# A change to a kernel

A Trainium2 kernel in raw Bass. Each change is traced through the code before it is run; then its result is given, and at the end why.

## The inputs

From the reference program:

~~~python
D_MODEL = 1024
BATCH = 1
SEQ = 128
DEPTH = 2
DEC_BATCH = 1
DEC_SEQ = 512
PAST_LEN = 256
GRID_W = 64
HEAD_DIM = 64
N_Q_HEADS = 8
N_KV_HEADS = 2
GQA_GROUP = N_Q_HEADS // N_KV_HEADS
ATTN_WIDTH = N_Q_HEADS * HEAD_DIM
KV_WIDTH = N_KV_HEADS * HEAD_DIM
CONV_WIDTH = D_MODEL // 2
CONV_K = 3
POOL_WIDTH = D_MODEL // 2
POOL_WINDOWS = (2, 4, 8, 16)
POOL_GROUP = POOL_WIDTH // len(POOL_WINDOWS)
MIX_WIDTH = CONV_WIDTH + ATTN_WIDTH
EVEN_IN = 3 * CONV_WIDTH + ATTN_WIDTH + 2 * KV_WIDTH
ODD_IN = ATTN_WIDTH + 2 * KV_WIDTH + POOL_WIDTH
EVEN_SPLITS = (CONV_WIDTH, 2 * CONV_WIDTH, 3 * CONV_WIDTH, 3 * CONV_WIDTH + ATTN_WIDTH, 3 * CONV_WIDTH + ATTN_WIDTH + KV_WIDTH)
ODD_SPLITS = (ATTN_WIDTH, ATTN_WIDTH + KV_WIDTH, ATTN_WIDTH + 2 * KV_WIDTH)
Q_BLOCK = 128
WINDOW = 128
D_FF = 2816
N_EXPERTS = 8
TOP_K = 2
D_FF_EXPERT = 1024
ROPE_THETA = 10000.0
EPS = 1e-6
N_EVEN = (DEPTH + 1) // 2
N_ODD = DEPTH // 2
kernel_name = 'hybrid_flow_prefix_trunk'
~~~

The reference program's inputs, by name, type and shape:

~~~text
x_prompt: float32 [1, 128, 1024]
x_sample: float32 [1, 512, 1024]
cache_k: float32 [1, 2, 2, 256, 64]
cache_v: float32 [1, 2, 2, 256, 64]
c: float32 [1, 1024]
c_ctx: float32 [1024]
norm1: float32 [2, 1024]
norm2: float32 [2, 1024]
w_mod: float32 [2, 1024, 6144]
b_mod: float32 [2, 6144]
ev_w_in: float32 [1, 1024, 2304]
ev_conv: float32 [1, 3, 512]
ev_q_norm: float32 [1, 64]
ev_k_norm: float32 [1, 64]
ev_w_out: float32 [1, 1024, 1024]
od_w_in: float32 [1, 1024, 1280]
od_q_norm: float32 [1, 64]
od_k_norm: float32 [1, 64]
od_sink: float32 [1, 8]
od_pool_w: float32 [1, 4, 128, 128]
od_pool_scale: float32 [1, 512]
od_w_out: float32 [1, 1024, 1024]
ffn_w1: float32 [1, 1024, 2816]
ffn_w3: float32 [1, 1024, 2816]
ffn_w2: float32 [1, 2816, 1024]
moe_router: float32 [1, 1024, 8]
moe_router_b: float32 [1, 8]
moe_w1: float32 [1, 8, 1024, 1024]
moe_w3: float32 [1, 8, 1024, 1024]
moe_w2: float32 [1, 8, 1024, 1024]
~~~

## The kernel

This version passes the check below. Parts that the changes do not touch are left out, as marked.

~~~python
from contextlib import ExitStack
import concourse.bass as bass
from concourse import mybir
F32 = mybir.dt.float32
F32R = mybir.dt.float32r
I32 = mybir.dt.int32
ALU = mybir.AluOpType
ACT = mybir.ActivationFunctionType
AX = mybir.AxisListType.X
P = 128
D = 1024
KT = D // P
LAT, CTX = 512, 128
TOK = LAT + CTX
# ... lines 15 to 17 left out
HD = 64
SCALE = HD ** -0.5
EPS = 1e-6
# ... lines 21 to 26 stand in the diff
MAX_ITEMS = NE + 2 * TOK // (CAP + 1)
ROOM = MAX_ITEMS + 1
FFN_PARTS = (8, 8, 6)
# ... lines 30 to 34 left out
UNITS = 10
# ... lines 36 to 38 left out
S_OUT = (9, 52)
S_FFN = 13
S_MOE = 56
T_IN = (0, 134)
T_ATT = (18, 144)
T_OUT = (58, 184)
T_FFN = 66
# ... lines 46 to 56 left out
M_VAR = (2, 14)
M_LOGIT, M_RANK, M_MOE = 20, 21, 22
# ... lines 59 to 65 stand in the diff
_ROUTE = [("router", KT * NE), ("upper", P), ("desc", NE), ("thr", NCAND), ("cand", NCAND),
          ("u24", NCAND * NCAND), ("jidx", ROOM * NCAND)]
def offsets(table):
    out, at = {}, 0
# ... lines 70 to 73 left out
KEPT, NKEPT = offsets(_KEPT)
MIXER, NMIXER = offsets(_MIXER)
ROUTE, NROUTE = offsets(_ROUTE)
# ... lines 77 to 88 left out
def attn_tiles(layer, u):
# ... lines 90 to 92 left out
    for t in range((PAST + LAT) // P):
        b = t - PAST // P
        if layer == 0 or b < 0:
            out.append((t, 0, 4, {}))
        else:
# ... lines 98 to 104 stand in the diff
        def sem(name):
            return ctx.enter_context(nc.semaphore(name))
        xT = sb("xT", [P, KT, TOK])
# ... lines 108 to 118 stand in the diff
            at, full = KEPT[name]
            return kept[:, at + a:at + (full if n is None else a + n)]
        def tA(c, n=TOK):
# ... lines 122 to 127 stand in the diff
            with ExitStack() as r2:
                mix_hi = sb("mix_hi", [P, KT, TOK], F32R, r2)
                mix_lo = sb("mix_lo", [P, KT, TOK], F32R, r2)
# ... lines 131 to 133 left out
            with ExitStack() as r2:
                fh_hi = sb("fh_hi", [P, 8, TOK], F32R, r2)
                fh_lo = sb("fh_lo", [P, 8, TOK], F32R, r2)
# ... lines 137 to 150 left out
        with ExitStack() as r:
# ... lines 152 to 158 left out
            ident_r = sb("ident_r", [P, P], F32R, r)
            den_row = sb("den_row", [P, 2, P], F32, r)
# ... lines 161 to 170 left out
        selT = sb("selT", [P, 2, TOK], F32R)
        sb("region3_rest", [P, NMIXER - CAP - TT * CAP - 2 * TOK])
        def mx(name, a=0, n=None):
            at, full = MIXER[name]
            return mixer[:, at + a:at + (full if n is None else a + n)]
        def ro(name, a=0, n=None):
            at, full = ROUTE[name]
# ... lines 178 to 180 left out
        rowmax_r = sb("rowmax_r", [P, 2, 4], F32R)
# ... lines 182 to 185 left out
        sink8 = sb("sink8", [P, 8])
        sinkcur = sb("sinkcur", [P, 2, 4])
# ... lines 188 to 200 stand in the diff
        sq_ready, sq_used, scaled, h_hi_done, h_ready = (sem(n) for n in ("sq_ready", "sq_used", "scaled", "h_hi_done", "h_ready"))
        prod_hi, prod_lo = sem("prod_hi"), sem("prod_lo")
        zsq_ready, zn_ready, rotated, k_hi_done = sem("zsq_ready"), sem("zn_ready"), sem("rotated"), sem("k_hi_done")
        pooled, pool_hi, pads_zero = sem("pooled"), sem("pool_hi"), sem("pads_zero")
        pool_step, cached_ready, keys_ready, q_hi_done, q_lo_done, max_ready, max_turned, max_in, sink_in = (sem(n) for n in (
            "pool_step", "cached_ready", "keys_ready", "q_hi_done", "q_lo_done", "max_ready", "max_turned", "max_in", "sink_in"))
        scores_done, exp_done, values_done, inverse_done, out_hi_done, out_kept = (sem(n) for n in (
            "scores_done", "exp_done", "values_done", "inverse_done", "out_hi_done", "out_kept"))
        kv_out, y_out = sem("kv_out"), sem("y_out")
        rw_hi_done, rw_ready, gap_ready, gap_exp, mask_ready, routed = (
            sem(n) for n in ("rw_hi_done", "rw_ready", "gap_ready", "gap_exp", "mask_ready", "routed"))
# ... lines 212 to 226 left out
        def half(n, it=0, step=0):
            return n // 2 + it * (step // 2)
        def taken(eng, t, it=0, step=0):
# ... lines 230 to 233 left out
        def norm_row(j):
            return q[:, j - 1] if j else k[:]
# ... lines 236 to 259 left out
        def head(u, i):
            g = u % 2
            return slice(4 * g, 4 * g + 4) if u >= CTX_UNITS else bass.ds(i + (4 * g + u // 2), 1)
        def key_step(l, u, k=0):
            return STEPS * l + (6 * u + k if u <= CTX_UNITS else 6 * CTX_UNITS + u - CTX_UNITS + k)
# ... lines 265 to 273 stand in the diff
                    sp.wait_ge(w_lo_done, i * 2 + (c - 1))
                    sp.dma_start(raw[c][:], ws_d[bass.ds(i * 2 + c, 1)].rearrange("a p (k n) -> (a p) k n", k=8)
                                 ).then_inc(slab_in[c], 16)
            n_items = items(sp)
            with sp.If(n_items > NE):
                with sp.Fori(NE, n_items) as j:
                    e = sp.value_load(item_no[0:1, bass.ds(j, 1)], min_val=0, max_val=NE - 1)
                    for c2 in range(ITEM_SLABS // 2):
                        for c in range(2):
                            sp.wait_ge(w_lo_done, j * ITEM_SLABS + (S_MOE + 2 * c2 + c - 1))
                            sp.dma_start(raw[c][:], ws_d[bass.ds(e * ITEM_SLABS + (S_MOE + 2 * c2 + c), 1)].rearrange(
                                "a p (k n) -> (a p) k n", k=8)).then_inc(slab_in[c], 16)
            for c in range(2):
                sp.wait_ge(w_lo_done, n_items * ITEM_SLABS + (S_MOE - 1 + c))
                sp.dma_start(raw[c][:], ws_d[S_MOE + c].rearrange("p (k n) -> p k n", k=8)).then_inc(slab_in[c], 16)
            for c in range(2):
                sp.wait_ge(tile_free[c], n_items * (ITEM_TILES // 2) + T_ITEM // 2)
            sp.dma_start(y_d, xT[:]).then_inc(y_out, 16)
            sp.wait_ge(y_out, 16)
# ... lines 293 to 300 stand in the diff
                ins.then_inc(pool_step, 1)
# ... lines 302 to 310 stand in the diff
                pool.wait_ge(tile_done, T_ATT[l])
# ... lines 312 to 327 left out
                G.tensor_copy(ident_r[:], ident).then_inc(cached_ready, 1)
                pool.wait_ge(cached_ready, l + 1)
                def unit(u, nu, i):
                    n = UNITS * l + u + 1
                    pool.wait_ge(po_free, i * 2 + (O_ATT[l] + u + 1))
                    pool.wait_ge(out_kept, i * 2 + ((UNITS + 2) * l + u + 2))
                    G.tensor_copy(unit_mix(mix_hi, u, i), blocks(att_out(u))).then_inc(out_hi_done, 1)
                    pool.wait_ge(out_hi_done, i * 2 + n)
                    G.tensor_tensor(unit_mix(mix_lo, u, i), blocks(att_out(u)), unit_mix(mix_hi, u, i).bitcast(F32), ALU.subtract
                                    ).then_inc(out_kept, 1)
# ... lines 338 to 344 stand in the diff
            pool.dma_start(iota[:], iota_d).then_inc(iota_in, 16)
# ... lines 346 to 360 stand in the diff
                return pp[t % 2]
            def three(out, a_hi, a_lo, b_hi, b_lo, first, last, n):
                for x, y, f in ((a_hi, b_hi, first), (a_hi, b_lo, False), (a_lo, b_hi, False)):
                    end = last and x is a_lo
# ... lines 365 to 371 stand in the diff
                    for kt in range(kk):
                        pe.wait_ge(h_ready, ready + kt + 1)
                        for c in range(2):
                            w = (slice(None), kt, slice(c * P, c * P + P))
                            ins = three(outs[c], w_hi[s % 2][w], w_lo[s % 2][w], b_hi[:, kt], b_lo[:, kt], kt == 0, kt == kk - 1, n)
                            if kt == kk - 1:
                                ins.then_inc(tile_done, 1)
                    return
                for c in range(2):
                    out = tile_slot(t + c, it, tstep)
                    if c == 0:
                        pe.wait_ge(w_hi_done, it * sstep + (s + 1))
                        pe.wait_ge(w_lo_done, it * sstep + (s + 1))
                    for kt in range(kk):
# ... lines 386 to 393 stand in the diff
            def norm(n):
                use_pm(M_NORM[n])
                for kt in range(KT):
                    pe.wait_ge(sq_ready, KT * n + kt + 1)
                    for lo, hi in ((0, HALF), (HALF, TOK)):
                        last = mm(pm[:, at_bank(lo, hi)], ones, tA(kt % 2)[:, lo:hi], start=kt == 0, stop=kt == KT - 1)
                    last.then_inc(sq_used if kt < KT - 1 else pm_done, 1)
# ... lines 401 to 412 stand in the diff
                if l == 1:
                    for g in range(4):
                        pe.wait_ge(pooled, g + 1)
                        use_pm(M_POOL + g)
                        for a, b, x in pieces:
                            at = a + (8 if x == 0 else CTX0 - LAT)
# ... lines 419 to 427 left out
                for j in range(5):
                    pe.wait_ge(zsq_ready, 5 * l + j + 1)
                    use_pm(M_VAR[l] + j)
                    for lo, hi in ((0, HALF), (HALF, TOK)):
                        last = mm(pm[:, at_bank(lo, hi)], mx("blk"), tA(j % 2)[:, lo:hi], start=True, stop=True)
                    last.then_inc(pm_done, 1)
# ... lines 434 to 446 stand in the diff
                    out, at = tile_slot(T_ATT[l] + 4 * u + b, i, 8), 0
                    for k0, n, mask in attn_blocks(l, u)[b]:
                        last = mm(out[:, at:at + n], qA[u % 2][:, b * P:(b + 1) * P], keysA[u % 2][:, k0:k0 + n],
# ... lines 450 to 454 left out
                def turn_max(u, i):
                    pe.wait_ge(max_ready, i * 2 + (UNITS * l + u + 1))
# ... lines 457 to 463 stand in the diff
                    x = key_step(l, u, k)
                    at, keys = slice(b0 * P, b1 * P), slice(t * P, (t + 1) * P)
# ... lines 466 to 468 left out
                    if k == 0:
                        pe.wait_ge(q_lo_done, i * 2 + (UNITS * l + u + 1))
                    mm(bank[:, at], keysA[u % 2][:, keys], qA[u % 2][:, at], start=True, stop=False)
                    if k == 0:
                        pe.wait_ge(max_in, i * 2 + (UNITS * l + u + 1))
# ... lines 474 to 477 left out
                def values(u, k, i):
# ... lines 479 to 481 left out
                    if k == 0:
# ... lines 483 to 489 stand in the diff
                       ).then_inc(values_done, 1)
# ... lines 491 to 506 left out
            def project_out(l):
                pe.wait_ge(out_kept, (UNITS + 2) * (l + 1))
                if l == 0:
                    pe.wait_ge(prod_lo, P_FFN)
                else:
# ... lines 512 to 537 stand in the diff
                use_pm(M_LOGIT)
# ... lines 539 to 561 left out
            def experts():
# ... lines 563 to 570 left out
                def slots(j):
                    if isinstance(j, int):
                        pe.wait_ge(pm_free, M_MOE)
# ... lines 574 to 580 stand in the diff
                    for sl in range(2):
                        for t in range(TT):
                            last = mm(po[:, sl:sl + 1], onehot[:, t, sl * P:(sl + 1) * P].bitcast(F32),
# ... lines 584 to 591 left out
                with pe.Fori(0, n_items) as j:
# ... lines 593 to 633 left out
                    for d in range(KT):
                        out = tile_slot(T + COMBINE_AT + d, j, ITEM_TILES)
                        for sl in range(2):
                            for y in (y_hi, y_lo):
                                for lo, hi in ((0, HALF), (HALF, TOK)):
                                    last = mm(out[:, at_bank(lo, hi)], y[:, sl, d * P:(d + 1) * P], selT[:, sl, lo:hi],
# ... lines 640 to 649 stand in the diff
            attention(0)
            project_out(0)
            norm(1)
# ... lines 653 to 662 left out
        def _(act):
            A = nc.scalar.activation
# ... lines 665 to 669 left out
            def norm(n):
                l, second = divmod(n, 2)
                if n == 0:
                    act.wait_ge(x_in, 16)
                for kt in range(KT):
                    if n:
                        taken(act, (T_OUT[0], T_IN[1] - KT, T_OUT[1])[n - 1] + kt)
                    if kt >= 2:
                        act.wait_ge(sq_used, (KT - 1) * n + kt - 1)
                    A(tA(kt % 2), xT[:, kt], ACT.Square, scale=D ** -0.5).then_inc(sq_ready, 1)
                act.wait_ge(pm_done, M_NORM[n] + 1)
                A(two(tB(0)), banks(pm), ACT.Sqrt, bias=eps[:]).then_inc(pm_free, 1)
                for kt in range(KT):
                    act.wait_ge(scaled, KT * n + kt + 1)
                    for x, (a, b) in enumerate(((0, LAT), (LAT, TOK))):
                        last = A(h_hi[:, kt, a:b], tA(kt % 2)[:, a:b], ACT.Identity, bias=modv[:, NMOD * l + 24 * second + kt, x:x + 1])
                    last.then_inc(h_hi_done, 1)
# ... lines 687 to 689 left out
            def project_in(l):
# ... lines 691 to 708 left out
                else:
                    act.wait_ge(pads_zero, 2)
                    for n in range(2):
                        hi(s + 1)
                        for c in range(2):
# ... lines 714 to 717 left out
                            for a, b, x in pieces:
                                at = a + (8 if x == 0 else CTX0 - LAT)
# ... lines 720 to 722 left out
            def qk_norm(l):
# ... lines 724 to 736 left out
                for j in range(5):
# ... lines 738 to 744 left out
                    if j == 2:
                        act.wait_ge(rotated, 5 * l + 1)
                        for g in range(2):
                            rows, _ = unit_rows(g)
                            A(keysA[g][rows, PAST:KEYS], k[rows], ACT.Copy).then_inc(k_hi_done, 1)
                            last = A(keysB[g][0:HD, PAST:KEYS], k[rows], ACT.Copy)
                        last.then_inc(keys_ready, 1)
                act.dma_start(newk_d[l], k[:, LAT:TOK]).then_inc(kv_out, 16)
                act.dma_start(newv_d[l], v[:, LAT:TOK]).then_inc(kv_out, 16)
            def attention(l):
                act.wait_ge(rotated, 5 * l + 5)
                def q_hi(u, i):
                    for half_rows in (slice(0, HD), slice(HD, P)):
                        A(blocks(qA[u % 2][half_rows]), unit_q(u, i), ACT.Copy).then_inc(q_hi_done, 1)
# ... lines 759 to 765 stand in the diff
                        for b in range(parts):
                            at = slice(b * 512 // parts, (b + 1) * 512 // parts)
# ... lines 768 to 806 left out
            def routing():
# ... lines 808 to 810 left out
                for n in range(0, 2 * TT, 2):
                    act.wait_ge(tile_done, T_TOK + n + 1)
                    dst = (tok_hi if n < TT else tok_lo)[:, n % TT]
                    A(dst, pp[n % 2][:, :], ACT.Copy).then_inc(tile_free[n % 2], 1)
                act.wait_ge(gap_ready, 1)
                A(rc[:, 5, 0:TT], rc[:, 4, 0:TT], ACT.Exp).then_inc(gap_exp, 1)
            def experts():
                n_items = items(act)
                def hi_item(c, j, done, i=0):
                    act.wait_ge(slab_in[c % 2], j * (8 * ITEM_SLABS) + i * 16 + 16 * ((S_MOE + c) // 2 + 1))
                    act.wait_ge(tile_done, done)
                    A(w_hi[c % 2][:], raw[c % 2][:], ACT.Copy).then_inc(w_hi_done, 1)
                def slots(j):
# ... lines 824 to 830 stand in the diff
                with act.Fori(0, n_items) as j:
                    t = T_ITEM
                    with act.Fori(0, 4) as i:
                        for c in range(2):
                            act.wait_ge(tile_done, j * ITEM_TILES + i * 4 + (t + c + 1))
                            A(tA(c, CAP), pp[(t + c) % 2][:, 0:CAP], ACT.Silu).then_inc(tile_free[(t + c) % 2], 1)
                        hi_item(2, j, j * ITEM_TILES + i * 4 + (t + 2), i)
                        for c in range(2):
                            act.wait_ge(tile_free[c], j * (ITEM_TILES // 2) + i * 2 + ((t + 2) // 2 + 1))
                            A(e_hi[:, bass.ds(i * 2 + c, 1)], tB(c, CAP).unsqueeze(1), ACT.Copy).then_inc(prod_hi, 1)
# ... lines 841 to 846 left out
                        hi_item(10 + n, j, j * ITEM_TILES + (t + OUT_AT[n] + 2))
# ... lines 848 to 854 stand in the diff
            qk_norm(0)
# ... lines 856 to 868 left out
            experts()
# ... lines 870 to 876 stand in the diff
                dve.wait_ge(dve_step, steps[0])
# ... lines 878 to 892 stand in the diff
                dve.wait_ge(pm_free, M_NORM[n] + 1)
                step(V.reciprocal(tB(0), tB(0)))
                def scale(kt):
                    if kt >= 2:
                        dve.wait_ge(h_ready, KT * n + kt - 1)
                    for x, (a, b) in enumerate(((0, LAT), (LAT, TOK))):
                        last = V.scalar_tensor_tensor(tA(kt % 2)[:, a:b], xT[:, kt, a:b], gainA[:, kt, x:x + 1], tB(0)[:, a:b],
                                                      ALU.mult, ALU.mult)
                    last.then_inc(scaled, 1)
                scale(0)
                for kt in range(KT):
                    if kt < KT - 1:
                        scale(kt + 1)
                    dve.wait_ge(h_hi_done, KT * n + kt + 1)
                    for x, (a, b) in enumerate(((0, LAT), (LAT, TOK))):
                        last = V.scalar_tensor_tensor(h_lo[:, kt, a:b], tA(kt % 2)[:, a:b], modv[:, sh + kt, x:x + 1],
                                                      h_hi[:, kt, a:b].bitcast(F32), ALU.add, ALU.subtract)
# ... lines 910 to 922 stand in the diff
                    w = [kp("conv", 4 * x + g, 1) for x in range(3)]
                    step(V.tensor_scalar(y, u, w[1], None, ALU.mult))
# ... lines 925 to 928 left out
                    V.tensor_tensor(two(tB(c)), banks(pp[(t + c) % 2]), two(y), ALU.mult).then_inc(tile_free[(t + c) % 2], 1)
# ... lines 930 to 951 left out
            def pool_lo(g):
                dve.wait_ge(pool_hi, g + 1)
                V.scalar_tensor_tensor(two(mix_lo[:, 4 + g]), banks(pm), kp("pscale", g, 1), two(mix_hi[:, 4 + g].bitcast(F32)),
                                       ALU.mult, ALU.subtract).then_inc(pm_free, 1)
# ... lines 956 to 961 stand in the diff
                    return
                step(V.memset(tmpB[:], 0.0))
                V.memset(tA(0, PADW), 0.0).then_inc(pads_zero, 1)
                V.memset(tA(1, PADW), 0.0).then_inc(pads_zero, 1)
# ... lines 966 to 972 left out
            def qk_norm(l):
                dve.wait_ge(mixer_in, 16)
                for j in range(5):
                    z, r = norm_row(j), tB(j % 2)
                    dve.wait_ge(pm_free, M_VAR[l] + j + 1)
# ... lines 978 to 984 stand in the diff
                    if j == 3:
# ... lines 986 to 990 left out
            def attention(l):
# ... lines 992 to 997 left out
                def maxima(u, i):
# ... lines 999 to 1008 left out
                    for sink, to in ((kp("sink"), None), (sink8, 1)):
                        col = sink[:, head(u, i)]
                        if u < CTX_UNITS:
                            col = col.to_broadcast([P, 4])
# ... lines 1013 to 1032 left out
            def add_tile(t, d, gate, it=0, tstep=0, dyn=None):
                dve.wait_ge(tile_done, it * tstep + (t + 1))
                for a, b, x in pieces:
                    last = V.scalar_tensor_tensor(xT[:, d, a:b], pp[t % 2][:, at_bank(a, b)], modv[:, gate + d, x:x + 1], xT[:, d, a:b],
# ... lines 1037 to 1053 stand in the diff
                            V.tensor_tensor(two(tB(c)), banks(pp[(t + c) % 2]), two(tA(c)), ALU.mult).then_inc(tile_free[(t + c) % 2], 1)
                        for c in range(2):
# ... lines 1056 to 1067 stand in the diff
                def row(i):
                    return rt[:, i].rearrange("p (t e) -> p t e", e=NE)
                def col(i):
# ... lines 1071 to 1133 left out
            def experts():
# ... lines 1135 to 1151 left out
                with dve.Fori(0, n_items) as j:
                    t = T_ITEM
                    slots(j + 1)
                    with dve.Fori(0, 4) as i:
# ... lines 1156 to 1161 left out
                        for c in range(2):
                            dve.wait_ge(prod_hi, j * 8 + i * 2 + (P_MOE + c + 1))
                            at = (slice(None), bass.ds(i * 2 + c, 1))
# ... lines 1165 to 1169 left out
                    def outputs(n):
                        for sl in range(2):
                            dve.wait_ge(yhi_done, j * 8 + (2 * n + sl + 1))
                            at = (slice(None), sl, slice(n * SLAB, (n + 1) * SLAB))
# ... lines 1174 to 1187 left out
                    for d in range(KT):
                        add_tile(t + COMBINE_AT + d, d, NMOD + 40, j, ITEM_TILES)
            V.memset(eps[:], EPS).then_inc(eps_set, 1)
# ... lines 1191 to 1213 stand in the diff
    import numpy as np
    f = np.float32
    eye = np.eye(P, dtype=f)
    rot = np.zeros((P, P), f)
# ... lines 1218 to 1247 left out
def lay_out(x):
# ... lines 1249 to 1251 left out
    def columns(a):
        return np.ascontiguousarray(a.reshape(-1, P).T)
    def slabs(w, order=None):
        kk, n = w.shape
# ... lines 1256 to 1268 left out
    at = 0
    for hidden in FFN_PARTS:
# ... lines 1271 to 1276 left out
    parts.append(slabs(np.concatenate([oo[heads], oo[512:]])))
    for e in range(NE):
# ... lines 1279 to 1285 stand in the diff
        return np.concatenate([a[0], a[0]])[:, None]
    def rows(a):
        return np.broadcast_to(a.reshape(1, -1), (P, a.size))
    kc = x["cache_k"][0].transpose(0, 1, 3, 2).reshape(2, P, PAST).transpose(1, 0, 2).reshape(P, -1)
# ... lines 1290 to 1296 stand in the diff
        "poolw": x["od_pool_w"][0].transpose(1, 0, 2).reshape(P, -1),
        "router": x["moe_router"][0].reshape(KT, P, NE).transpose(1, 0, 2).reshape(P, -1),
    }
    data.update(consts)
# ... lines 1301 to 1307 stand in the diff
    from concourse.bass_utils import run_bass_kernel_spmd
    given = {n: np.asarray(a) for n, a in inputs.items()}
    nc = bacc.Bacc("TRN2", target_bir_lowering=False, num_devices=1)
    arrays, args = {}, []
    for name, a in lay_out(given).items():
        a = np.ascontiguousarray(a)
        arrays[f"in_{name}"] = a
        args.append(nc.dram_tensor(f"in_{name}", a.shape, mybir.dt.from_np(a.dtype), kind="ExternalInput").ap())
    for name, shape in (("out_y", (P, KT, TOK)), ("out_k", (2, P, CTX)), ("out_v", (2, P, CTX))):
        args.append(nc.dram_tensor(name, shape, F32, kind="ExternalOutput").ap())
# ... lines 1318 to 1323 left out
~~~

## The check

Each version is built for the chip and then run in the instruction-level simulator with its race detector on. The run must end, and the outputs must be finite and agree with the reference within bounds. A version can fail by a data race, a semaphore race, a deadlock, NaN or inf, wrong values, a read of memory that it has not written, or a refusal by the build. The simulator fills memory that was never written with NaN and refuses most reads of bytes that still belong to an earlier tile.

## Change 1, to the kernel above

~~~diff
--- before.py
+++ after.py
@@ -21,6 +21,7 @@
 NMOD = 6 * D // P
 SLAB = 256
 NE = 8
+MOD_FIRST = 16
 CAP = 256
 ROUNDS = -(-TOK // CAP)
 NCAND = ROUNDS * NE
@@ -59,7 +60,7 @@
 O_ROT = (0, 15)
 O_ATT = (5, 20)
 P_CONV, P_FFN, P_MOE = 0, 4, 26
-_KEPT = [("bmod", 2 * NMOD), ("norm1", 2 * KT), ("norm2", 2 * KT), ("cond", 2 * KT), ("conv", 12),
+_KEPT = [("bmod", 2 * NMOD), ("norm1", 2 * KT), ("norm2", 2 * KT), ("conv", 12),
          ("pscale", 4), ("gain", 4), ("sink", 8), ("rbias", NE), ("edge", 64), ("ident", P), ("ones", P)]
 _MIXER = [("kc", 2 * PAST), ("vc", 2 * PAST), ("poolw", 4 * P), ("rot", P), ("blk", P), ("mprev", P),
           ("mnext", P), ("cos", LAT), ("sin", LAT)]
@@ -98,7 +99,7 @@
             masks = {b + o: m for o, m in ((-1, 0), (1, 1)) if 0 <= b + o < 4}
             out.append((t, max(b - 1, 0), min(b + 2, 4), masks))
     return out
-def build(nc, xT_d, kept_d, mixer_d, route_d, iota_d, wmod_d, ws_d, y_d, newk_d, newv_d):
+def build(nc, xT_d, kept_d, mixer_d, route_d, iota_d, cond_d, wmod_d, ws_d, y_d, newk_d, newv_d):
     with ExitStack() as ctx:
         def sb(name, shape, dt=F32, scope=ctx):
             return scope.enter_context(nc.sbuf_tensor(name, shape, dt))
@@ -108,11 +109,11 @@
         raw = [sb(f"raw{i}", [P, 8, SLAB]) for i in range(2)]
         w_hi = [sb(f"w_hi{i}", [P, 8, SLAB], F32R) for i in range(2)]
         w_lo = [sb(f"w_lo{i}", [P, 8, SLAB], F32R) for i in range(2)]
-        modraw = [sb(f"modraw{i}", [P, 8, P]) for i in range(4)]
+        modraw = [sb(f"modraw{i}", [P, D]) for i in range(2)]
         kept = sb("kept", [P, NKEPT])
         modv = sb("modv", [P, 2 * NMOD, 2])
         gainA = sb("gainA", [P, KT, 2])
-        scond = sb("scond", [P, KT, 2])
+        scond = sb("scond", [P, 2, D])
         tmpA = sb("tmpA", [P, 2 * PADW])
         tmpB = sb("tmpB", [P, 2 * PADW])
         def kp(name, a=0, n=None):
@@ -122,6 +123,10 @@
             return tmpA[:, c * PADW:c * PADW + n]
         def tB(c, n=TOK):
             return tmpB[:, c * PADW:c * PADW + n]
+        with ExitStack() as r:
+            mod_first = [sb("mod_first0", [P, 8, D], F32, r)]
+            with ExitStack() as r2:
+                mod_first.append(sb("mod_first1", [P, 8, D], F32, r2))
         with ExitStack() as r:
             h_hi = sb("h_hi", [P, KT, TOK], F32R, r)
             h_lo = sb("h_lo", [P, KT, TOK], F32R, r)
@@ -188,13 +193,15 @@
         eps = sb("eps", [P, 1])
         pp = [ctx.enter_context(nc.psum_tensor(f"pp{i}", [P, 1024], F32)) for i in range(2)]
         pm = ctx.enter_context(nc.psum_tensor("pm", [P, 1024], F32))
-        po = ctx.enter_context(nc.psum_tensor("po", [P, 512], F32))
-        pmod = ctx.enter_context(nc.psum_tensor("pmod", [P, 512], F32))
+        popr = ctx.enter_context(nc.psum_tensor("popr", [P, 1024], F32))
+        po, prow = popr[:, 0:512], popr[:, 512:1024]
+        mod_prod = popr
         kept_in, x_in, mixer_in, route_in, iota_in = (sem(n) for n in ("kept_in", "x_in", "mixer_in", "route_in", "iota_in"))
         slab_in = [sem(f"slab_in{i}") for i in range(2)]
-        mod_in = [sem(f"mod_in{i}") for i in range(4)]
+        mod_in = [sem(f"mod_in{i}") for i in range(2)]
         w_hi_done, w_lo_done = sem("w_hi_done"), sem("w_lo_done")
-        cond_ready, mod_used, mod_kept = sem("cond_ready"), sem("mod_used"), sem("mod_kept")
+        mod_first_in = [sem(f"mod_first_in{i}") for i in range(4)]
+        cond_in, cond_ready, mod_used, mod_kept = (sem(n) for n in ("cond_in", "cond_ready", "mod_used", "mod_kept"))
         tile_done = sem("tile_done")
         tile_free = [sem(f"tile_free{i}") for i in range(2)]
         pm_done, pm_free, po_done, po_free = sem("pm_done"), sem("pm_free"), sem("po_done"), sem("po_free")
@@ -265,9 +272,14 @@
         @block.sync
         def _(sp):
             sp.dma_start(kept[:], kept_d).then_inc(kept_in, 16)
+            sp.dma_start(scond[:], cond_d).then_inc(cond_in, 16)
+            for b in range(4):
+                sp.dma_start(mod_first[b // 2][:, 4 * (b % 2):4 * (b % 2) + 4], wmod_d[4 * b:4 * b + 4].rearrange("t p k -> p t k")
+                             ).then_inc(mod_first_in[b], 16)
+                if b == 0:
+                    sp.dma_start(xT[:], xT_d).then_inc(x_in, 16)
             for c in range(2):
                 sp.dma_start(raw[c][:], ws_d[c].rearrange("p (k n) -> p k n", k=8)).then_inc(slab_in[c], 16)
-            sp.dma_start(xT[:], xT_d).then_inc(x_in, 16)
             sp.dma_start(mixer[:], mixer_d).then_inc(mixer_in, 16)
             with sp.Fori(1, (S_MOE + ITEM_SLABS * NE) // 2) as i:
                 for c in range(2):
@@ -293,8 +305,8 @@
             sp.wait_ge(kv_out, 64)
         @block.gpsimd
         def _(pool):
-            for c in range(4):
-                pool.dma_start(modraw[c][:], wmod_d[c].rearrange("p (k n) -> p k n", k=8)).then_inc(mod_in[c], 16)
+            for c in range(2):
+                pool.dma_start(modraw[c][:], wmod_d[MOD_FIRST + c]).then_inc(mod_in[c], 16)
             steps = [0]
             def alone(ins):
                 steps[0] += 1
@@ -302,9 +314,9 @@
                 pool.wait_ge(pool_step, steps[0])
             def load_mods(a, b):
                 with pool.Fori(a, b) as i:
-                    for c in range(4):
-                        pool.wait_ge(mod_used, i * 4 + (c - 3))
-                        pool.dma_start(modraw[c][:], wmod_d[bass.ds(i * 4 + c, 1)].rearrange("a p (k n) -> (a p) k n", k=8)
+                    for c in range(2):
+                        pool.wait_ge(mod_used, i * 4 + 2 * (MOD_FIRST + c - 1))
+                        pool.dma_start(modraw[c][:], wmod_d[bass.ds(i * 2 + (MOD_FIRST + c), 1)].rearrange("a p k -> (a p) k")
                                        ).then_inc(mod_in[c], 16)
             def attention(l):
                 G = nc.gpsimd
@@ -338,7 +350,7 @@
                 units(pool, unit)
             load_mods(1, 9)
             attention(0)
-            load_mods(9, 2 * NMOD // 4)
+            load_mods(9, (2 * NMOD - MOD_FIRST) // 2)
             attention(1)
             pool.wait_ge(tile_done, T_OUT[1] + 8)
             pool.dma_start(route[:], route_d).then_inc(route_in, 16)
@@ -346,15 +358,6 @@
         @block.tensor
         def _(pe):
             mm = nc.tensor.matmul
-            def mods(n0, count, it=0, step=0):
-                for c in range(count):
-                    n = n0 + c
-                    pe.wait_ge(mod_in[n % 4], 16 * (n // 4 + 1) + it * (16 * step // 4))
-                    col = it * (2 * step) + 2 * (n - (NMOD if n >= NMOD - 4 else 0))
-                    for kt in range(KT):
-                        last = mm(pmod[:, bass.ds(col, 2)], modraw[n % 4][:, kt, :], scond[:, kt, :],
-                                  start=kt == 0, stop=kt == KT - 1)
-                    last.then_inc(mod_used, 1)
             def tile_slot(t, it, step):
                 if t >= 2 or step:
                     pe.wait_ge(tile_free[t % 2], half(t, it, step))
@@ -365,7 +368,7 @@
                     for lo, hi in ((0, HALF), (HALF, TOK)) if n == TOK else ((0, n),):
                         ins = mm(out[:, at_bank(lo, hi)], x, y[:, lo:hi], start=f, stop=end)
                 return ins
-            def slab(s, t, b_hi, b_lo, n=TOK, kk=KT, it=0, sstep=0, tstep=0, ready=None, mod=None, each=1, mstep=0):
+            def slab(s, t, b_hi, b_lo, n=TOK, kk=KT, it=0, sstep=0, tstep=0, ready=None):
                 if ready is not None:
                     outs = [tile_slot(t + c, it, tstep) for c in range(2)]
                     pe.wait_ge(w_lo_done, s + 1)
@@ -386,8 +389,6 @@
                         w = (slice(None), kt, slice(c * P, c * P + P))
                         ins = three(out, w_hi[s % 2][w], w_lo[s % 2][w], b_hi[:, kt], b_lo[:, kt], kt == 0, kt == kk - 1, n)
                     ins.then_inc(tile_done, 1)
-                    if mod is not None:
-                        mods(mod + c * each, each, it, mstep)
             def use_pm(m):
                 if not (isinstance(m, int) and m == 0):
                     pe.wait_ge(pm_free, m)
@@ -401,12 +402,9 @@
             def project_in(l):
                 s, t = S_IN[l], T_IN[l]
                 slab(s, t, h_hi, h_lo, ready=KT * 2 * l)
-                if l == 0:
-                    pe.wait_ge(mod_kept, 1)
                 with pe.Fori(0, (4, 2)[l]) as i:
                     for c in range(2):
-                        slab(s + 1 + c, t + 2 + 2 * c, h_hi, h_lo, it=i, sstep=2, tstep=4,
-                             mod=16 + 2 * c if l == 0 else None, mstep=4)
+                        slab(s + 1 + c, t + 2 + 2 * c, h_hi, h_lo, it=i, sstep=2, tstep=4)
             def qk_norm(l):
                 if l == 0:
                     pe.wait_ge(mixer_in, 16)
@@ -434,13 +432,11 @@
                     pe.wait_ge(zn_ready, 5 * l + j + 1)
                     if O_ROT[l] + j:
                         pe.wait_ge(po_free, O_ROT[l] + j)
-                    mm(po[:], mx("rot"), norm_row(j)[:, 0:LAT], start=True, stop=True).then_inc(po_done, 1)
+                    mm(po, mx("rot"), norm_row(j)[:, 0:LAT], start=True, stop=True).then_inc(po_done, 1)
             def attention(l):
                 pe.wait_ge(cached_ready, l + 1)
                 pe.wait_ge(keys_ready, 2 * l + 2)
                 pe.wait_ge(pm_free, M_VAR[l] + 5)
-                if l == 0:
-                    pe.wait_ge(mod_kept, 2)
                 def max_scores(u, b, i):
                     if b == 0:
                         pe.wait_ge(q_hi_done, i * 4 + 2 * (UNITS * l + u + 1))
@@ -457,7 +453,7 @@
                     if l or u:
                         pe.wait_ge(max_in, i * 2 + (UNITS * l + u))
                     for b in range(4):
-                        last = mm(pmod[0:1, b * P:(b + 1) * P], rowmax_r[:, u % 2, b:b + 1], ident_r[:], start=True, stop=True)
+                        last = mm(prow[0:1, b * P:(b + 1) * P], rowmax_r[:, u % 2, b:b + 1], ident_r[:], start=True, stop=True)
                     last.then_inc(max_turned, 1)
                 def scores(u, k, i):
                     t, b0, b1, masks = attn_tiles(l, u)[k]
@@ -483,7 +479,7 @@
                         pe.wait_ge(po_free, i * 2 + (O_ATT[l] + u))
                         if l == 1:
                             pe.wait_ge(sink_in, i * 2 + (u + 1))
-                            mm(po[:], den_row[HD:HD + 1, u % 2], tA(u % 2, 512)[HD:HD + 1], start=True, stop=False)
+                            mm(po, den_row[HD:HD + 1, u % 2], tA(u % 2, 512)[HD:HD + 1], start=True, stop=False)
                     pe.wait_ge(exp_done, i * 12 + (x + 1))
                     at = slice(b0 * P, b1 * P)
                     mm(po[:, at], vals[u % 2][:, t], probs[x % 3][:, at], start=k == 0 and l == 0, stop=k == len(tiles) - 1
@@ -512,26 +508,22 @@
                     pe.wait_ge(pm_free, M_NORM[3])
                 with pe.Fori(0, 2) as i:
                     for c in range(2):
-                        slab(S_OUT[l] + c, T_OUT[l] + 2 * c, mix_hi, mix_lo, it=i, sstep=2, tstep=4,
-                             mod=32 + 4 * c if l == 0 else None, each=2, mstep=8)
+                        slab(S_OUT[l] + c, T_OUT[l] + 2 * c, mix_hi, mix_lo, it=i, sstep=2, tstep=4)
             def ffn():
-                s, t, p, m = S_FFN, T_FFN, P_FFN, NMOD
+                s, t, p = S_FFN, T_FFN, P_FFN
                 for n, hidden in enumerate(FFN_PARTS):
                     if n == 0:
                         slab(s, t, h_hi, h_lo, ready=KT)
                         slab(s + 1, t + 2, h_hi, h_lo)
-                        m -= 4
-                        pe.wait_ge(mod_kept, 3)
                     with pe.Fori(int(n == 0), hidden // 2) as i:
                         for c in range(2):
-                            slab(s + c, t + 2 * c, h_hi, h_lo, it=i, sstep=2, tstep=4, mod=m + 2 * c, mstep=4)
-                    s, t, p, m = s + hidden, t + 2 * hidden, p + hidden, m + 2 * hidden
+                            slab(s + c, t + 2 * c, h_hi, h_lo, it=i, sstep=2, tstep=4)
+                    s, t, p = s + hidden, t + 2 * hidden, p + hidden
                     pe.wait_ge(prod_lo, p)
                     with pe.Fori(0, 2) as i:
                         for c in range(2):
-                            slab(s + c, t + 2 * c, fh_hi, fh_lo, kk=hidden, it=i, sstep=2, tstep=4,
-                                 mod=m + 2 * c if n == 0 else None, mstep=4)
-                    s, t, m = s + 4, t + 8, m + 8 * (n == 0)
+                            slab(s + c, t + 2 * c, fh_hi, fh_lo, kk=hidden, it=i, sstep=2, tstep=4)
+                    s, t = s + 4, t + 8
             def routing():
                 pe.wait_ge(h_ready, 4 * KT)
                 pe.wait_ge(rw_ready, 1)
@@ -574,7 +566,7 @@
                     else:
                         pe.wait_ge(slots_kept, j)
                     turned = [pm[:, t * P:(t + 1) * P] for t in range(TT)]
-                    turned += [pmod[:, t * P:(t + 1) * P] for t in range(4)] + [po[:, P:2 * P]]
+                    turned += [prow[:, t * P:(t + 1) * P] for t in range(4)] + [po[:, P:2 * P]]
                     for n, out in enumerate(turned):
                         sl, t = divmod(n, TT)
                         nc.tensor.transpose(out, onehot[:, t, sl * P:(sl + 1) * P].bitcast(F32), ident)
@@ -640,10 +632,6 @@
                                               start=sl == 0 and y is y_hi, stop=sl == 1 and y is y_lo)
                         last.then_inc(tile_done, 1)
                     slots(j + 1)
-            pe.wait_ge(cond_ready, 1)
-            mods(0, 4)
-            with pe.Fori(1, 4) as i:
-                mods(0, 4, it=i, step=4)
             norm(0)
             project_in(0)
             qk_norm(0)
@@ -759,7 +747,7 @@
                 def max_row(u, i):
                     act.wait_ge(max_turned, i * 2 + (UNITS * l + u + 1))
                     row = qB[u % 2][HD:HD + 1]
-                    A(row, pmod[0:1, :], ACT.Copy).then_inc(max_in, 1)
+                    A(row, prow[0:1, :], ACT.Copy).then_inc(max_in, 1)
                     if l == 1:
                         act.wait_ge(max_in, i * 2 + (UNITS * l + u + 1))
                         parts = 4 if u >= CTX_UNITS else 1
@@ -824,7 +812,7 @@
                     act.wait_ge(slots_turned, j + 1)
                     A(gslot[:], po[:, 0:2], ACT.Copy)
                     A(selT[:, 0], pm[:, 0:TOK], ACT.Copy)
-                    A(selT[:, 1, 0:512], pmod[:, :], ACT.Copy)
+                    A(selT[:, 1, 0:512], prow, ACT.Copy)
                     A(selT[:, 1, 512:TOK], po[:, P:2 * P], ACT.Copy).then_inc(slots_kept, 1)
                 slots(0)
                 hi_item(1, 0, T_ITEM)
@@ -848,7 +836,8 @@
                     slots(j + 1)
             act.wait_ge(eps_set, 1)
             act.wait_ge(kept_in, 16)
-            A(scond[:].rearrange("p k c -> p (k c)"), kp("cond"), ACT.Silu).then_inc(cond_ready, 1)
+            act.wait_ge(cond_in, 16)
+            A(scond[:], scond[:], ACT.Silu).then_inc(cond_ready, 1)
             hi(0)
             norm(0)
             project_in(0)
@@ -870,7 +859,7 @@
         @block.vector
         def _(dve):
             V = nc.vector
-            steps = [0]
+            steps, kept_mods = [0], [0]
             def step(ins):
                 steps[0] += 1
                 ins.then_inc(dve_step, 1)
@@ -878,15 +867,33 @@
             def lo(s, it=0, sstep=0):
                 dve.wait_ge(w_hi_done, it * sstep + (s + 1))
                 V.tensor_tensor(w_lo[s % 2][:], raw[s % 2][:], w_hi[s % 2][:].bitcast(F32), ALU.subtract).then_inc(w_lo_done, 1)
+            def first_mods():
+                dve.wait_ge(cond_ready, 1)
+                for n in range(MOD_FIRST):
+                    if n % 4 == 0:
+                        dve.wait_ge(mod_first_in[n // 4], 16)
+                    dot(mod_first[n // 8][:, n % 8], n, 0)
+            def dot(w, n, at):
+                for x in range(2):
+                    if n or x:
+                        dve.wait_ge(mod_used, at * 2 + (2 * n + x))
+                    V.scalar_tensor_tensor(mod_prod[:], w, 1.0, scond[:, x], ALU.mult, ALU.mult,
+                                           accum_out=modv[:, bass.ds(at + n, 1), x:x + 1].rearrange("p a c -> p (a c)")
+                                           ).then_inc(mod_used, 1)
+            def mods(n0, count, it=0, step=0):
+                for c in range(count):
+                    n = n0 + c
+                    dve.wait_ge(mod_in[n % 2], it * (16 * step // 2) + 16 * ((n - MOD_FIRST) // 2 + 1))
+                    dot(modraw[n % 2][:], n, it * step)
             def keep_mods(n0, n):
-                dve.wait_ge(mod_used, n0 + n)
-                c = n0 % NMOD
-                V.tensor_tensor(modv[:, n0:n0 + n], pmod[:, 2 * c:2 * (c + n)].rearrange("p (n c) -> p n c", c=2),
+                kept_mods[0] += 1
+                dve.wait_ge(mod_used, 2 * (n0 + n))
+                V.tensor_tensor(modv[:, n0:n0 + n], modv[:, n0:n0 + n],
                                 kp("bmod", n0, n).unsqueeze(2).to_broadcast([P, n, 2]), ALU.add).then_inc(mod_kept, 1)
-            def norm(n, kept_mods):
+                dve.wait_ge(mod_kept, kept_mods[0])
+            def norm(n):
                 l, second = divmod(n, 2)
                 sh = NMOD * l + 24 * second
-                dve.wait_ge(mod_kept, kept_mods)
                 step(V.scalar_tensor_tensor(gainA[:], modv[:, sh + 8:sh + 16], 1.0,
                                             kp(("norm1", "norm2")[second], KT * l, KT).unsqueeze(2).to_broadcast([P, KT, 2]),
                                             ALU.add, ALU.mult))
@@ -910,13 +917,17 @@
                     last.then_inc(h_ready, 1)
             def conv(n):
                 s, t = S_IN[0] + 3 + 3 * n, T_IN[0] + 6 + 6 * n
+                m = 22 + 5 * n
                 lo(s + 1)
+                mods(m, 2)
                 lo(s + 2)
+                mods(m + 2, 1)
                 for c in range(2):
                     taken(dve, t + c)
                     dve.wait_ge(tile_done, t + 2 + c + 1)
                     V.tensor_tensor(two(tB(c)), banks(pp[(t + c) % 2]), two(tA(c)), ALU.mult).then_inc(tile_free[(t + c) % 2], 1)
                 lo(s + 3)
+                mods(m + 3, 2)
                 for c in range(2):
                     u, y, g = tB(c), tA(c), 2 * n + c
                     taken(dve, t + 2 + c)
@@ -956,6 +967,8 @@
             def project_in(l):
                 for n in range(3):
                     lo(S_IN[l] + n + 1)
+                    if l == 0:
+                        mods(MOD_FIRST + 2 * n, 2)
                 if l == 0:
                     for n in range(2):
                         conv(n)
@@ -978,7 +991,7 @@
                     step(V.reciprocal(r, r))
                     V.scalar_tensor_tensor(z, z, kp("gain", 2 * l + (j == 0), 1), r, ALU.mult, ALU.mult).then_inc(zn_ready, 1)
                     dve.wait_ge(po_done, 5 * l + j + 1)
-                    V.tensor_tensor(r[:, 0:LAT], po[:], mx("sin"), ALU.mult).then_inc(po_free, 1)
+                    V.tensor_tensor(r[:, 0:LAT], po, mx("sin"), ALU.mult).then_inc(po_free, 1)
                     step(V.tensor_tensor(z[:, 0:LAT], z[:, 0:LAT], mx("cos"), ALU.mult))
                     dve.wait_ge(po_free, O_ROT[l] + j + 1)
                     V.tensor_tensor(z[:, 0:LAT], z[:, 0:LAT], r[:, 0:LAT], ALU.add).then_inc(rotated, 1)
@@ -1037,17 +1050,23 @@
                                                   ALU.mult, ALU.add)
                 last.then_inc(tile_free[t % 2], 1)
             def project_out(l):
+                dve.wait_ge(po_free, O_ATT[l] + UNITS)
                 for n in range(4):
                     s = S_OUT[l] + n
                     lo(s + 1)
+                    if l == 0:
+                        mods(32 + 2 * n, 2)
                     for c in range(2):
                         add_tile(T_OUT[l] + 2 * n + c, 2 * n + c, NMOD * l + 16)
             def ffn():
-                s, t, p = S_FFN, T_FFN, P_FFN
-                for hidden in FFN_PARTS:
+                s, t, p, m = S_FFN, T_FFN, P_FFN, 40
+                for part, hidden in enumerate(FFN_PARTS):
+                    spare = 1 if part == 0 else 2
                     with dve.Fori(0, hidden // 2) as i:
                         lo(s + 1, i, 2)
+                        mods(m, spare, i, 2 * spare)
                         lo(s + 2, i, 2)
+                        mods(m + spare, spare, i, 2 * spare)
                         for c in range(2):
                             taken(dve, t + c, i, 4)
                             dve.wait_ge(tile_done, i * 4 + (t + 2 + c + 1))
@@ -1056,12 +1075,16 @@
                             dve.wait_ge(prod_hi, i * 2 + (p + c + 1))
                             at = (slice(None), bass.ds(i * 2 + c, 1))
                             V.tensor_tensor(fh_lo[at], tB(c).unsqueeze(1), fh_hi[at].bitcast(F32), ALU.subtract).then_inc(prod_lo, 1)
-                    s, t, p = s + hidden, t + 2 * hidden, p + hidden
+                    s, t, p, m = s + hidden, t + 2 * hidden, p + hidden, m + spare * hidden
+                    if part == 0:
+                        keep_mods(40, 8)
+                    spare = 1 if part == 2 else 2
                     for n in range(4):
                         lo(s + 1)
+                        mods(m, spare)
                         for c in range(2):
                             add_tile(t + c, 2 * n + c, 40)
-                        s, t = s + 1, t + 2
+                        s, t, m = s + 1, t + 2, m + spare
             def routing():
                 dve.wait_ge(rw_hi_done, 1)
                 V.tensor_tensor(rw_lo[:], ro("router"), rw_hi[:].bitcast(F32), ALU.subtract).then_inc(rw_ready, 1)
@@ -1191,23 +1214,24 @@
             dve.wait_ge(kept_in, 16)
             step(V.tensor_scalar(sink8[:], kp("sink"), 1 / SCALE, None, ALU.mult))
             lo(0)
-            keep_mods(0, 16)
-            norm(0, 1)
+            first_mods()
+            keep_mods(0, MOD_FIRST)
+            norm(0)
             project_in(0)
             keep_mods(16, 16)
             qk_norm(0)
             attention(0)
             project_out(0)
-            keep_mods(32, 16)
-            norm(1, 3)
+            keep_mods(32, 8)
+            norm(1)
             ffn()
             keep_mods(48, 48)
-            norm(2, 4)
+            norm(2)
             project_in(1)
             qk_norm(1)
             attention(1)
             project_out(1)
-            norm(3, 4)
+            norm(3)
             routing()
             experts()
 def shape_constants():
@@ -1279,7 +1303,8 @@
         a, b = slabs(x["moe_w1"][0, e]), slabs(x["moe_w3"][0, e])
         parts += [np.stack([a, b], axis=1).reshape(8, P, -1), slabs(x["moe_w2"][0, e])]
     ws = np.concatenate(parts)
-    wmod = x["w_mod"].reshape(2, KT, P, NMOD, P).transpose(0, 3, 2, 1, 4).reshape(2 * NMOD, P, KT * P)
+    wmod = x["w_mod"].transpose(0, 2, 1).reshape(2 * NMOD, P, D)
+    cond = np.broadcast_to(np.stack([x["c"][0], x["c_ctx"]]), (P, 2, D))
     tokens = np.concatenate([x["x_sample"][0], x["x_prompt"][0]])
     xT = tokens.T.reshape(KT, P, TOK).transpose(1, 0, 2)
     def gain(a):
@@ -1290,7 +1315,6 @@
     vc = x["cache_v"][0].transpose(0, 2, 1, 3).reshape(2, 2, P, P).transpose(2, 0, 1, 3).reshape(P, -1)
     data = {
         "bmod": columns(x["b_mod"]), "norm1": columns(x["norm1"]), "norm2": columns(x["norm2"]),
-        "cond": np.stack([columns(x["c"]), columns(x["c_ctx"])], axis=2).reshape(P, -1),
         "conv": columns(x["ev_conv"][0]), "pscale": columns(x["od_pool_scale"]),
         "gain": np.concatenate([gain(x[n]) for n in ("ev_q_norm", "ev_k_norm", "od_q_norm", "od_k_norm")], axis=1),
         "sink": rows(x["od_sink"]), "rbias": rows(x["moe_router_b"]), "kc": kc, "vc": vc,
@@ -1301,7 +1325,7 @@
     def pack(table):
         return np.concatenate([data[n] for n, _ in table], axis=1)
     return {"xT": xT, "kept": pack(_KEPT), "mixer": pack(_MIXER), "route": pack(_ROUTE), "iota": data["iota"],
-            "wmod": wmod, "ws": ws}
+            "cond": cond, "wmod": wmod, "ws": ws}
 def kernel(**inputs):
     import numpy as np
     import concourse.bacc as bacc
~~~

### Trace

1. Hunks in order.
- `MOD_FIRST = 16`; `cond` leaves `_KEPT`; `build` gains `cond_d`.
- `modraw` becomes 2×[P,1024]; `scond` becomes [P,2,1024].
- New scoped `mod_first0/1`, each [P,8,1024] fp32, closed just before the `h_hi` scope opens.
- `po` and `pmod` merge into `popr` (`po` = 0:512, `prow` = 512:1024); `mod_prod = popr`.
- Semaphores: two `mod_in`, four `mod_first_in`, new `cond_in`.
- Sync loads `scond`, the `mod_first` quarters and an earlier `xT`.
- Pool loads tiles 16 and up, waiting on `mod_used`.
- PE loses `mods`, the `mod_kept` waits and the `cond_ready` wait; `pmod` becomes `prow`.
- ACT runs Silu in place on `scond`.
- DVE gains `first_mods`, `dot`, `mods`, a new `keep_mods`, calls in conv, project_in, project_out and ffn, and a `po_free` wait.
- Host layouts of `wmod` and `cond` change.

2. Space. `modraw` goes from 4×4096 to 2×4096 bytes, saving 8192. `scond` goes from 64 to 8192, and `kept` shrinks by 64. The persistent total falls by 128 bytes. The scoped pair takes 65536 bytes, against `h_hi`+`h_lo` (40960) plus `mix_hi`+`mix_lo` (40960) = 81920 in the scope that reuses the space. PSUM holds four [P,1024] tensors, 8 banks as before.

3. `mod_used` and `mod_in` counts. Each `dot` adds 2, so 16 tiles give 32. Pool load i=1, c=0 fetches tile 18 and waits 4+2·15=34, the end of tile 16's dot in the same slot. For c=1 it waits 36, the end of tile 17. The last load, i=39, c=1, fetches tile 78+17=95 and waits 156+32=188, the end of tile 93. On DVE, n=16 waits `mod_in[0]` 16 and n=18 waits 32, matching the initial load and i=1. In the ffn loop, part 0 has step 2: 40+2i waits 16i+16·13, and at i=0 tile 40 is the 13th load of slot 0. With spare=2 the step is 4, so 32 per trip for two loads per slot. The counts agree.

4. Coverage and deadlock. Tiles run 16–21 in project_in, 22–31 in conv and 32–39 in project_out. The ffn runs 40–47, 48–55, 56–71, 72–79, 80–91 and 92–95. `load_mods(1, 9)` reaches tile 33, whose wait is 32+32=64, the end of tile 31 in conv(1). Pool therefore enters `attention(0)` in time. The load of tile 34 waits 68−2=66, the end of tile 32 in project_out, after Pool's attention. Gate 40 is kept by `keep_mods(40, 8)` before the first `add_tile(..., 40)`. No cycle forms.

5. Values and legality. `wmod[n][p,k]` equals `w_mod[l][k, n·128+p]`, and the dot over k with silu(cond) gives the former matmul column. `dot` has two SBUF inputs starting at partition 0 and an fp32 PSUM output. `keep_mods` waits 2·(n0+n), the last accumulator write, then waits its own `mod_kept`. Each dot waits on its predecessor, so the writes to `mod_prod` are ordered. `modv` is written by `accum_out` before `keep_mods` reads it.

6. Does the scratch `popr` collide with PE or ACT? Dots 0–31 finish before DVE's `zn_ready`, which PE waits on before `mm(po, mx("rot"), ...)`. Dots from 32 onward follow `dve.wait_ge(po_free, O_ATT[0] + UNITS)` = 15, the release of the last unit's `po`. ACT's read of `prow` precedes `max_in`, which precedes that unit's scores and values. Dots end at tile 95, and `keep_mods(48, 48)` precedes layer 1's use. The Trainium skill page "PSUM — Partial Sum Buffer" states that VectorE writes leave the written-bits alone, and the printed layer-0 first matmuls carry `start=True`. The wait on 15 closes this one.

7. Aliasing of `mod_first`. The scope closes, so `h_hi` starts at the same base B.
- `mod_first0` covers B..B+32768 and `mod_first1` covers B+32768..B+65536.
- `h_hi` covers B..B+20480 and `h_lo` covers B+20480..B+40960.
- `mix_hi` and `fh_hi` start at B+40960, `mix_lo` and `fh_lo` at B+61440.

The writers follow one at a time:
- `h_hi` is written by ACT after `scaled`, which DVE raises after `keep_mods(0, 16)`. That waits `mod_used` ≥ 32, and all four `mod_first_in` waits lie before it.
- `h_lo` is written by DVE later still.
- In layer 0 `mix_*` is written from conv products and attention, both after `tile_done` of layer-0 slabs, which need `h_ready`.
- Pool's `attention` begins with `pool.wait_ge(tile_done, T_ATT[l])`.

All printed compute writers come after the last read of `mod_first`.

8. Does the early `mixer` DMA land in those bytes? `sp.dma_start(mixer[:], mixer_d)` is issued at start with no wait, in flight with the `mod_first` loads and before DVE reads them. The Trainium skill page "DMA: Bandwidth & Descriptors" states that DMAs on one queue are not ordered. `mixer` holds 512+512+512+4·128+1024 = 3072 floats, with PAST = 256. The line `sb("region3_rest", [P, NMIXER - CAP - TT * CAP - 2 * TOK])` pads a third region to NMIXER: 3072−256−1280−1280 = 256. This places `mixer` in region 3, shared with `selT` and the `onehot`-sized tensors. The allocation of `mixer` and most of the scope at line 151 are left out. In the passing version the mixer DMA also ran from the start while `h_hi`, `h_lo` and `mix_*` (conv, before `mixer_in` is used in qk_norm) were written. So `mixer` is live together with them and cannot lie within B..B+81920, a range that contains both `mod_first` tensors. That arithmetic closes it.

9. Removed waits.
- PE's `cond_ready` wait guarded only `mods`. PE's `norm(0)` reads `ones` from `kept` after `sq_ready`, and ACT raises that after `act.wait_ge(kept_in, 16)`.
- PE's `mod_kept` waits guarded `pmod` columns, which no longer hold mods.
- ACT's bias reads of `modv` follow `scaled`, hence the matching keep.
- `norm(1)` needs mods 24–39, kept by `keep_mods(16, 16)` and `keep_mods(32, 8)`.
- `norm(3)` uses mods kept by `keep_mods(48, 48)`.
- DVE reads `xT` after `pm_free`, which chains back to `x_in`.
- In project_in and conv, the added dots wait only on their predecessors and on Pool loads, which depend at most on earlier dots.

10. Semaphore ambiguity. Each `mod_first_in[b]` and `cond_in` has one DMA. Each `mod_in` slot has one DMA in flight, since a reload waits for the dot that consumed the prior load. `mod_used` and `mod_kept` have one incrementing engine each. The `po_free` wait at 15 lies at the next group's base (O_ROT[1] = 15), and that group's increments come later on the chain.

11. Weighing. No fault follows from the printed lines. The riskiest new accesses are the DVE scratch write over `po`/`prow` after attention, closed by `dve.wait_ge(po_free, O_ATT[l] + UNITS)`, and the reuse of `mod_first` bytes, closed by `keep_mods(0, MOD_FIRST)`. Residual risks are a race on aliased bytes in the omitted scopes and a refusal of the dynamically indexed `accum_out`, on which the Trainium skill does not say. The version is expected to pass.

Verdict before the run: it passes the check (chance of passing: 66 in 100).

### Result

The version passed the check.

## Why change 1 passed

A near version failed with a data race:

~~~text
RaceCondition: Single-core race (core 0)
WRITE(popr) without proper synchronization with prior op WRITE(popr) which is DVE instruction #4, but this WRITE is only synchronized with DVE instructions through #2.
Prior Instruction I-6033 : DVE TensorScalarPtr wait:S[mod_first_in0]>=16 out=[dt.float32@popr_set:[[1024, 128], [1, 1024]], dt.float32@modv_set:[[192, 128], [1, 1]]] in=[dt.float32@mod_first0_set:[[8192, 128], [1, 1024]], 1, dt.float32@scond_set:[[2048, 128], [1, 1024]]] op0=AluOpType.mult reverse0=False op1=AluOpType.mult reverse1=False apply_transpose=False is_tensor_scalar_addr=False is_scalar_tensor_tensor=True is_tensor_tensor_scan=False negate_second_output=False 
[cut]
~~~

From that version to this one:

~~~diff
--- before.py
+++ after.py
@@ -316,5 +316,5 @@
                 with pool.Fori(a, b) as i:
                     for c in range(2):
-                        pool.wait_ge(mod_used, i * 2 + (MOD_FIRST + c - 1))
+                        pool.wait_ge(mod_used, i * 4 + 2 * (MOD_FIRST + c - 1))
                         pool.dma_start(modraw[c][:], wmod_d[bass.ds(i * 2 + (MOD_FIRST + c), 1)].rearrange("a p k -> (a p) k")
                                        ).then_inc(mod_in[c], 16)
@@ -873,18 +873,20 @@
                     if n % 4 == 0:
                         dve.wait_ge(mod_first_in[n // 4], 16)
-                    dot(mod_first[n // 8][:, n % 8], n)
-            def dot(w, n):
+                    dot(mod_first[n // 8][:, n % 8], n, 0)
+            def dot(w, n, at):
                 for x in range(2):
-                    last = V.scalar_tensor_tensor(mod_prod[:], w, 1.0, scond[:, x], ALU.mult, ALU.mult,
-                                                  accum_out=modv[:, bass.ds(n, 1), x:x + 1].rearrange("p a c -> p (a c)"))
-                last.then_inc(mod_used, 1)
+                    if n or x:
+                        dve.wait_ge(mod_used, at * 2 + (2 * n + x))
+                    V.scalar_tensor_tensor(mod_prod[:], w, 1.0, scond[:, x], ALU.mult, ALU.mult,
+                                           accum_out=modv[:, bass.ds(at + n, 1), x:x + 1].rearrange("p a c -> p (a c)")
+                                           ).then_inc(mod_used, 1)
             def mods(n0, count, it=0, step=0):
                 for c in range(count):
                     n = n0 + c
                     dve.wait_ge(mod_in[n % 2], it * (16 * step // 2) + 16 * ((n - MOD_FIRST) // 2 + 1))
-                    dot(modraw[n % 2][:], it * step + n)
+                    dot(modraw[n % 2][:], n, it * step)
             def keep_mods(n0, n):
                 kept_mods[0] += 1
-                dve.wait_ge(mod_used, n0 + n)
+                dve.wait_ge(mod_used, 2 * (n0 + n))
                 V.tensor_tensor(modv[:, n0:n0 + n], modv[:, n0:n0 + n],
                                 kp("bmod", n0, n).unsqueeze(2).to_broadcast([P, n, 2]), ALU.add).then_inc(mod_kept, 1)
@@ -1049,4 +1051,5 @@
                 last.then_inc(tile_free[t % 2], 1)
             def project_out(l):
+                dve.wait_ge(po_free, O_ATT[l] + UNITS)
                 for n in range(4):
                     s = S_OUT[l] + n
~~~

Every `dot` writes its full product into one scratch, `mod_prod = popr`, so all 192 `scalar_tensor_tensor` instructions (96 tiles × 2) write the same 1024 columns from VectorE. The line that orders them is `dve.wait_ge(mod_used, at * 2 + (2 * n + x))`, together with `.then_inc(mod_used, 1)` on each instruction. Instruction 2n+x starts only after its predecessor has completed, and only the first (`n` and `x` both 0) skips the wait.

The near version had no such wait and incremented only on `last`. Its message names WRITE(popr) against the prior WRITE(popr) of I-6033, the dot carrying `wait:S[mod_first_in0]>=16`. The later write is cut from the message; it is likely the `x` = 1 dot of tile 0. The rule comes from the message: the race detector does not take queue order on VectorE as ordering two writes of the same bytes.

The doubled count carries into `keep_mods` (`2 * (n0 + n)`, 32 for the first 16 tiles) and into the Pool wait (4+30 = 34 before tile 18 refills slot 0). The line `dve.wait_ge(po_free, O_ATT[l] + UNITS)`, 15 in layer 0, holds dots 32 onward back until the last unit's `po` is released; its omission alone is not run.

The product is never read. The Trainium skill page "VectorE: DVE Perf Modes" measures stale same-engine reads after writes and reports no measurement of two writes, so harm on a chip is not shown.

The trace in hindsight. Step 5 decided it: "Each dot waits on its predecessor" is the very wait the near version lacked, though it received one sentence and step 11 ranked two other accesses above it. The figures hold: "the load of tile 34 waits 68−2=66, the end of tile 32" stands in step 4 and is right; in step 3 the counts 34, 36 and 188 also recount. Step 8 rested on a left-out allocation (the place of `mixer`), and step 6 on left-out lines for the `prow`, `max_in` and `po_free` chain. The result settles those and the dynamically indexed `accum_out` for the build and simulator only.

To carry over. When repeated VectorE instructions are kept only for `accum_out` and dump their main output into one shared scratch tile, check that a wait or an explicit drain orders each after the one before, since the race detector counts those unread writes. When the increments per tile change, recount every wait on that semaphore.
